# A change to a kernel

A Trainium2 kernel in raw Bass. Each change is traced through the code before it is run; then its result is given, and at the end why.

## The inputs

From the reference program:

~~~python
D_MODEL = 1024
BATCH = 1
SEQ = 4096
DEPTH = 1
CHUNK = 64
D_MIX = D_MODEL
SB_HEADS = 8
SB_HEAD_DIM = 64
SB_WIDTH = SB_HEADS * SB_HEAD_DIM
LRU_WIDTH = D_MIX - SB_WIDTH
LRU_BLOCKS = 8
LRU_BLOCK_W = LRU_WIDTH // LRU_BLOCKS
CONV_W = 4
RG_C = 8.0
Q_BLOCK = 128
N_GROUPS = 4
EXPERTS_PER_GROUP = 8
N_EXPERTS = N_GROUPS * EXPERTS_PER_GROUP
TOP_K_FINE = 2
D_EXPERT = 512
EPS = 1e-6
IN_COLS = 3 * SB_WIDTH + 2 * LRU_WIDTH
kernel_name = "hymba_stickbreak_rglru_hiermoe"
_drawn_inputs = setup_inputs
def setup_inputs(seed: int = 0) -> dict:
    key = jax.random.key(seed)
    ks = jax.random.split(key, 24)
    f32 = jnp.float32
    nrm = lambda k, shp, fan: jax.random.normal(k, shp, f32) * (fan ** -0.5)
    u_dec = jax.random.uniform(ks[10], (LRU_WIDTH,), f32, 0.9, 0.999)
    a0 = u_dec ** (1.0 / RG_C)
    lam = jnp.log(a0) - jnp.log1p(-a0)
    return {
        "x": jax.random.normal(ks[0], (BATCH, SEQ, D_MODEL), f32),
        "norm1_g": 1.0 + 0.05 * jax.random.normal(ks[1], (D_MODEL,), f32),
        "w_in": nrm(ks[2], (D_MODEL, IN_COLS), D_MODEL),
        "conv_w": nrm(ks[3], (CONV_W, LRU_WIDTH), CONV_W),
        "conv_b": 0.02 * jax.random.normal(ks[4], (LRU_WIDTH,), f32),
        "w_rgate": nrm(ks[5], (LRU_BLOCKS, LRU_BLOCK_W, LRU_BLOCK_W), LRU_BLOCK_W),
        "b_rgate": 0.02 * jax.random.normal(ks[6], (LRU_WIDTH,), f32),
        "w_igate": nrm(ks[7], (LRU_BLOCKS, LRU_BLOCK_W, LRU_BLOCK_W), LRU_BLOCK_W),
        "b_igate": 0.02 * jax.random.normal(ks[8], (LRU_WIDTH,), f32),
        "lam": lam,
        "sb_norm_g": 1.0 + 0.05 * jax.random.normal(ks[9], (SB_WIDTH,), f32),
        "lru_norm_g": 1.0 + 0.05 * jax.random.normal(ks[11], (LRU_WIDTH,), f32),
        "w_out": nrm(ks[12], (D_MIX, D_MODEL), D_MIX),
        "norm2_g": 1.0 + 0.05 * jax.random.normal(ks[13], (D_MODEL,), f32),
        "w_group": nrm(ks[14], (D_MODEL, N_GROUPS), D_MODEL),
        "b_group": 0.01 * jax.random.normal(ks[15], (N_GROUPS,), f32),
        "w_fine": nrm(ks[16], (D_MODEL, N_EXPERTS), D_MODEL),
        "b_fine": 0.01 * jax.random.normal(ks[17], (N_EXPERTS,), f32),
        "w_e_gate": nrm(ks[18], (N_EXPERTS, D_MODEL, D_EXPERT), D_MODEL),
        "w_e_up": nrm(ks[19], (N_EXPERTS, D_MODEL, D_EXPERT), D_MODEL),
        "w_e_down": nrm(ks[20], (N_EXPERTS, D_EXPERT, D_MODEL), D_EXPERT),
        "final_g": 1.0 + 0.05 * jax.random.normal(ks[21], (D_MODEL,), f32),
    }
def setup_inputs(seed=0):
    import zlib
    import numpy as np
    out = dict(_drawn_inputs(seed))
    spreads = {}
    factors = {'b_rgate': 6.326, 'b_igate': 5.089, 'b_group': 58.7, 'b_fine': 5.428}
    for name, (base, spread) in spreads.items():
        noise = np.random.default_rng([zlib.crc32(name.encode()), seed]).standard_normal(out[name].shape)
        drawn = base * np.exp(spread * noise) if base else spread * noise
        out[name] = __import__('jax').numpy.asarray(drawn.astype(out[name].dtype))
    for name, factor in factors.items():
        out[name] = (out[name] * factor).astype(out[name].dtype)
    return out
~~~

## The kernel

This version passes the check below. Parts that the changes do not touch are left out, as marked.

~~~python
from contextlib import ExitStack
import numpy as np
import concourse.bass as bass
from concourse import mybir
F32 = mybir.dt.float32
F32R = mybir.dt.float32r
BF16 = mybir.dt.bfloat16
I32 = mybir.dt.int32
U32 = mybir.dt.uint32
ALU = mybir.AluOpType
ACT = mybir.ActivationFunctionType
AX = mybir.AxisListType
P = 128
D = 1024
S = 4096
DC = D // P
GT = 512
NG = S // GT
TT = GT // P
NT = S // P
HD = 64
W_SB = 512
W_LRU = 512
NP = W_SB // P
NL = W_LRU // P
CONV = 4
# ... lines 27 to 33 left out
TOPK = 2
# ... lines 35 to 37 left out
WM = D * DE // P
LEAD = 2
PIECES = 4
MASKED = -1e30
VALID, LATER = S, 2 * S
def alloc(nc, ctx):
# ... lines 44 to 53 left out
    ps = lambda name, shape, dt=F32: ctx.enter_context(nc.psum_tensor(name, shape, dt))
    return sb, ps, sem
def hold(engine, k, semaphore, value):
    engine.wait_ge(semaphore, value)
    engine.sem_inc(k.passed, 1)
def f32(ap):
    return ap.bitcast(F32)
def constants(nc, k, io):
    with ExitStack() as ctx:
# ... lines 63 to 84 left out
        def _(sp):
            with nc.allow_non_contiguous_dma(reason="parameters of a few KB, once"):
                col = lambda v: v.rearrange("(c p) -> p c", p=P)
                for dst, src in ((k.g_norm1, io.norm1_g), (k.g_mix[:, 0:NP], io.sb_norm_g),
                                 (k.g_mix[:, NP:2 * NP], io.lru_norm_g), (k.conv_b, io.conv_b),
                                 (k.b_r, io.b_rgate), (k.b_i, io.b_igate), (k.lam, io.lam)):
                    sp.dma_start(dst[:], col(src)).then_inc(loaded, 16)
                sp.dma_start(k.conv_w[:], io.conv_w.rearrange("t (c p) -> p t c", p=P)).then_inc(loaded, 16)
            for dst, src in ((k.b_router[:, 0:NGRP], io.b_group), (k.b_router[:, NGRP:], io.b_fine)):
                sp.dma_start(dst, src.unsqueeze(0).partition_broadcast(P)).then_inc(loaded, 16)
            sp.wait_ge(loaded, 10 * 16)
        @block.vector
        def _(dve):
            dve.wait_ge(selected, 1)
            nc.vector.tensor_copy(k.ident_r[:], k.ident[:]).then_inc(filled, 1)
            dve.wait_ge(filled, 2)
class NormedGroups:
    def __init__(self, nc, k, io, sb, ps, sem, tag, normed=False):
        self.nc, self.k, self.io, self.normed = nc, k, io, normed
# ... lines 104 to 110 left out
        self.x_loaded = [sem(f"{tag}x_loaded{t}") for t in range(TT)]
# ... lines 112 to 118 left out
    def load(self, sp, G):
        for t in range(TT):
            sp.dma_start(self.x[:, t, :], self.io.x[bass.ds(G * GT + t * P, P), :]).then_inc(self.x_loaded[t], 16)
    def load_after(self, sp, G):
        hold(sp, self.k, self.transposed, G * DC + DC)
        self.load(sp, G + 1)
    def norm(self, act, G):
        nc = self.nc
        for t in range(TT):
            act.wait_ge(self.x_loaded[t], G * 16 + 16)
            if t > 0:
                act.wait_ge(self.squared, G * TT + t)
            nc.scalar.activation(self.junk[:], self.x[:, t, :], ACT.Square,
                                 accum_out=self.sumsq[:, t:t + 1]).then_inc(self.squared, 1)
        act.wait_ge(self.squared, G * TT + TT)
        nc.scalar.activation(self.rms[:], self.sumsq[:], ACT.Sqrt, scale=1.0 / D,
                             bias=self.k.eps[:]).then_inc(self.rms_ready, 1)
    def scale(self, dve, G):
        nc = self.nc
        if not self.normed:
            dve.wait_ge(self.rms_ready, G + 1)
            nc.vector.reciprocal(self.k.rinv[:, bass.ds(G * TT, TT)], self.rms[:]).then_inc(self.rinv_ready, 1)
            dve.wait_ge(self.rinv_ready, G + 1)
        for t in range(TT):
            if self.normed:
                dve.wait_ge(self.x_loaded[t], G * 16 + 16)
            nc.vector.tensor_scalar(self.x[:, t, :], self.x[:, t, :], self.k.rinv[:, bass.ds(G * TT + t, 1)], None,
                                    ALU.mult).then_inc(self.x_scaled, 1)
    def transpose(self, pe, G, c):
        nc = self.nc
        if c == 0:
            pe.wait_ge(self.x_scaled, G * TT + TT)
        pe.wait_ge(self.lo_ready, G * DC + c + 1)
        for t in range(TT):
            last = nc.tensor.transpose(self.tr[c % 2][:, t * P:(t + 1) * P], self.x[:, t, c * P:(c + 1) * P],
                                       self.k.ident[:])
        last.then_inc(self.transposed, 1)
    def high(self, act, G, chunks=range(DC)):
        nc = self.nc
        for c in chunks:
            act.wait_ge(self.transposed, G * DC + c + 1)
            nc.scalar.activation(self.hi[:, c, :], self.tr[c % 2][:], ACT.Copy,
                                 scale=self.k.g_norm1[:, c:c + 1]).then_inc(self.hi_ready, 1)
    def low(self, dve, G, chunks=range(DC)):
        nc = self.nc
        for c in chunks:
            dve.wait_ge(self.hi_ready, G * DC + c + 1)
            nc.vector.scalar_tensor_tensor(self.lo[:, c, :], self.tr[c % 2][:], self.k.g_norm1[:, c:c + 1],
                                           f32(self.hi[:, c, :]), ALU.mult, ALU.subtract).then_inc(self.lo_ready, 1)
    def product(self, pe, G, bank, weights, col, chunks):
        nc = self.nc
        for c in chunks:
            pe.wait_ge(self.lo_ready, G * DC + c + 3)
            for n, (w, u) in enumerate(((weights.hi, self.hi), (weights.hi, self.lo), (weights.lo, self.hi))):
# ... lines 173 to 181 stand in the diff
                last = self.product(pe, G, bank, weights, col, [c])
                if c == DC - 1:
                    last.then_inc(done, 1)
            if c + 2 < DC:
                self.transpose(pe, G, c + 2)
class SplitWeights:
    def __init__(self, nc, src, cols, sb, sem, tag, gain=None):
        self.nc, self.src, self.gain = nc, src, gain
        self.hi = sb(tag + "w_hi", [P, DC, cols], F32R)
        self.lo = sb(tag + "w_lo", [P, DC, cols], F32R)
        self.raw = sb(tag + "w_raw", [P, 2, cols])
# ... lines 193 to 202 left out
    def high(self, act, chunks=range(DC)):
        for c in chunks:
            act.wait_ge(self.arrived[c % 2], 16 * (c // 2 + 1))
            self.nc.scalar.activation(self.hi[:, c, :], self.raw[:, c % 2, :], ACT.Copy,
                                      scale=self.factor(c)).then_inc(self.high_ready, 1)
    def low(self, dve, chunks=range(DC)):
        for c in chunks:
            dve.wait_ge(self.high_ready, c + 1)
            self.nc.vector.scalar_tensor_tensor(self.lo[:, c, :], self.raw[:, c % 2, :], self.factor(c),
                                                f32(self.hi[:, c, :]), ALU.mult, ALU.subtract).then_inc(self.low_ready, 1)
def first_high(act, weights, ug):
    for c in range(DC):
        weights.high(act, [c])
        ug.high(act, 0, [c])
def first_low(dve, weights, ug):
    for c in range(DC):
        weights.low(dve, [c])
        ug.low(dve, 0, [c])
def qkv(nc, k, io):
    with ExitStack() as outer:
        sb, ps, sem = alloc(nc, outer)
        weights = SplitWeights(nc, io.w_in[:, 0:3 * W_SB], 3 * W_SB, sb, sem, "qkv_")
        with ExitStack() as ctx:
            sb, ps, sem = alloc(nc, ctx)
            ug = NormedGroups(nc, k, io, sb, ps, sem, "qkv_")
            out = [ps(f"qkv_out{i}", [P, GT]) for i in range(4)]
            dv_tr = [ps(f"qkv_dv_tr{i}", [P, GT]) for i in range(2)]
            st_hi = [sb(f"qkv_st_hi{i}", [P, GT], F32R) for i in range(4)]
            st_lo = [sb(f"qkv_st_lo{i}", [P, GT], F32R) for i in range(4)]
            v = sb("qkv_v", [P, NP, GT + 1])
            dv = sb("qkv_dv", [P, NP, GT])
            st_dv = [sb(f"qkv_st_dv{i}", [P, GT]) for i in range(2)]
            v_done = sem("qkv_v_done")
            v_copied = sem("qkv_v_copied")
            v_zeroed = sem("qkv_v_zeroed")
            dv_ready = sem("qkv_dv_ready")
            v_carried = sem("qkv_v_carried")
            dv_transposed = sem("qkv_dv_transposed")
            dv_staged = sem("qkv_dv_staged")
            dv_stored = [sem(f"qkv_dv_stored{i}") for i in range(2)]
            qk_done = sem("qkv_qk_done")
            qk_high = sem("qkv_qk_high")
# ... lines 245 to 304 stand in the diff
                    nc.vector.tensor_tensor(dv[:, j, :], v[:, j, 0:GT], v[:, j, 1:GT + 1],
                                            ALU.subtract).then_inc(dv_ready, 1)
                    nc.vector.tensor_copy(k.v_last[:, bass.ds(G * TT + j * NT, TT)], v[:, j, P::P])
                    dve.wait_ge(dv_ready, G * NP + j + 1)
# ... lines 309 to 318 stand in the diff
                dve.wait_ge(v_zeroed, 1)
                dve.sem_inc(v_carried, NP)
                dve.sem_inc(ug.lo_ready, 2)
                dve.sem_inc(qk_low, 4)
                dve.sem_inc(dv_transposed, NP)
# ... lines 324 to 349 stand in the diff
                    sp.sem_inc(s, 32)
                for s in dv_stored:
                    sp.sem_inc(s, 16)
                ug.load(sp, 0)
                weights.load(sp)
                with sp.Fori(0, NG - 1) as G:
                    sp_group(sp, G, False)
                sp_group(sp, NG - 1, True)
                for s in qk_stored:
                    sp.wait_ge(s, 32 * (2 * NG + 1))
                for s in dv_stored:
                    sp.wait_ge(s, 16 * (2 * NG + 1))
def lru(nc, k, io):
    with ExitStack() as outer:
        sb, ps, sem = alloc(nc, outer)
        weights = SplitWeights(nc, io.w_in[:, 3 * W_SB:], 2 * W_LRU, sb, sem, "lru_")
        gates = sb("lru_gates", [P, 2, NL, P])
        slope = sb("lru_slope", [P, NL])
        neg_slope = sb("lru_neg_slope", [P, NL])
        with ExitStack() as ctx:
# ... lines 370 to 372 left out
            exp_ready, step, slope_ready = sem("lru_exp_ready"), sem("lru_step"), sem("lru_slope_ready")
            ug = NormedGroups(nc, k, io, sb, ps, sem, "lru_", normed=True)
            out = [ps(f"lru_out{i}", [P, GT]) for i in range(4)]
            gate_out = [ps(f"lru_gate_out{i}", [P, GT]) for i in range(2)]
            H = CONV - 1
            xl = sb("lru_xl", [P, NL, GT + H])
            xc = sb("lru_xc", [P, 2, NL, GT])
            gelu = sb("lru_gelu", [P, NL, GT])
# ... lines 381 to 387 left out
            x_done = sem("lru_x_done")
            x_copied = sem("lru_x_copied")
            x_carried = sem("lru_x_carried")
            g_done = sem("lru_g_done")
            g_ready = sem("lru_g_ready")
            conv_step = sem("lru_conv_step")
            xc_ready = sem("lru_xc_ready")
            gate_done = sem("lru_gate_done")
            r_ready = sem("lru_r_ready")
            i_ready = sem("lru_i_ready")
# ... lines 398 to 406 left out
            out_ready = sem("lru_out_ready")
# ... lines 408 to 410 left out
            def sp_group(sp, G, last):
                if not last:
                    ug.load_after(sp, G)
            def sp_stores(sp, G):
                for j in range(NL):
                    hold(sp, k, out_ready, G * NL + j + NL + 1)
                    sp.dma_start(io.mix_t[W_SB + j * P:W_SB + (j + 1) * P, bass.ds(G * GT, GT)],
                                 sq[:, j, :]).then_inc(stored[j], 16)
            @block.sync
            def _(sp):
                for s in stored:
                    sp.sem_inc(s, 16)
                ug.load(sp, 0)
                sp.wait_ge(cleared, 1)
                for n, src in enumerate((io.w_rgate, io.w_igate)):
                    for half in range(2):
                        lanes = slice(64 * half, 64 * half + 64)
                        sp.dma_start(gates[lanes, n, :, 64 * half:64 * half + 64],
                                     src.rearrange("(j half) c d -> half c j d", half=2)[half]).then_inc(gates_loaded, 16)
                weights.load(sp)
                sp_group(sp, 0, False)
                with sp.Fori(1, NG - 1) as G:
                    sp_group(sp, G, False)
                    sp_stores(sp, G - 1)
                sp_stores(sp, NG - 2)
# ... lines 436 to 477 stand in the diff
                    nc.scalar.activation(a[:, j, :], r[:, j, :], ACT.Exp, scale=slope[:, j:j + 1]).then_inc(a_ready, 1)
# ... lines 479 to 484 stand in the diff
            @block.scalar
            def _(act):
# ... lines 487 to 504 stand in the diff
                                            k.conv_b[:, j:j + 1], ALU.mult, ALU.add).then_inc(conv_step, 1)
                    for n, tap in enumerate(range(H - 1, -1, -1)):
                        dve.wait_ge(conv_step, (G * NL + j) * H + n + 1)
                        last_step = nc.vector.scalar_tensor_tensor(
                            xc[:, (n + 1) % 2, j, :], xl[:, j, tap:tap + GT], k.conv_w[:, tap, j:j + 1],
                            xc[:, n % 2, j, :], ALU.mult, ALU.add)
# ... lines 511 to 527 stand in the diff
                    dve.wait_ge(out_ready, G * NL + j + 1)
                    nc.vector.tensor_tensor_scan(h[:, j, :], a[:, j, :], sq[:, j, :], state[:, j:j + 1],
                                                 ALU.mult, ALU.add).then_inc(h_ready, 1)
                for j in range(NL):
# ... lines 532 to 537 stand in the diff
                    count[0] += 1
                    instruction.then_inc(step, 1)
                    dve.wait_ge(step, count[0])
                link(nc.vector.tensor_scalar(w[:], k.lam[:], -1.0, None, ALU.mult))
                link(nc.vector.tensor_tensor(relu[:], k.lam[:], w[:], ALU.max))
                dve.wait_ge(exp_ready, 1)
                link(nc.vector.tensor_scalar(w[:], e[:], 2.0, None, ALU.add))
# ... lines 545 to 557 left out
                dve.sem_inc(slope_ready, 1)
            @block.vector
            def _(dve):
                dve_slope(dve)
                nc.vector.memset(xl[:], 0.0).then_inc(zeroed, 1)
                nc.vector.memset(state[:], 0.0).then_inc(zeroed, 1)
                dve.wait_ge(zeroed, 2)
                dve.sem_inc(x_carried, NL)
                dve.sem_inc(state_ready, NL)
                dve.sem_inc(ug.lo_ready, 2)
                dve.sem_inc(g_ready, NL)
                dve.sem_inc(out_ready, NL)
                dve.sem_inc(r_ready, 1)
                dve.sem_inc(i_ready, 1)
                dve.sem_inc(th_ready, NL)
                dve.sem_inc(h_ready, NL)
                dve.sem_inc(in_ready, NL)
# ... lines 575 to 589 stand in the diff
                with pool.Fori(0, NG) as G:
                    for j in range(NL):
                        pool.wait_ge(a_ready, G * NL + j + 1)
                        pool.wait_ge(stored[j], G * 16 + 16)
                        nc.gpsimd.tensor_tensor(sq[:, j, :], a[:, j, :], a[:, j, :], ALU.mult).then_inc(sq_ready, 1)
                    for j in range(NL):
# ... lines 596 to 598 left out
def attention(nc, k, io):
    units = [(G, c) for G in range(NG - 1, -1, -1) for c in range(G, -1, -1)]
# ... lines 601 to 603 left out
    scale = HD ** -0.5
    with ExitStack() as ctx:
# ... lines 606 to 608 left out
        dv = sb("att_dv", [P, NT, P])
        stay = sb("att_stay", [P, 4, 2 * GT])
        R = sb("att_R", [P, 3, 2, TT, GT])
        RT = sb("att_RT", [P, 2, 4, TT, 2, HD])
        stage = sb("att_stage", [P, 2, GT])
        z = [ps(f"att_z{i}", [P, 2 * GT]) for i in range(2)]
        rt = [ps(f"att_rt{half}", [P, 2, TT, HD]) for half in range(2)]
        out = [ps(f"att_out{i}", [P, GT]) for i in range(2)]
        chunk_loaded = [sem(f"att_chunk_loaded{g}") for g in range(NG)]
# ... lines 618 to 630 left out
        def bank_of(G):
            return (NG - 1 - G) % 2
        def load_pair(sp, hp, g, pairs):
            cols = slice(g * GT, (g + 1) * GT)
            for dst, src in pairs:
                sp.dma_start(f32(dst[:, cols]), src[bass.ds(hp * P, P), cols]).then_inc(chunk_loaded[g], 16)
        def load_queries(sp, hp, g):
            load_pair(sp, hp, g, ((q_hi, io.q_hi), (q_lo, io.q_lo)))
        def load_keys(sp, hp, g):
            load_pair(sp, hp, g, ((k_hi, io.k_hi), (k_lo, io.k_lo)))
            cols = slice(g * GT, (g + 1) * GT)
            sp.dma_start(dv[:, g * TT:(g + 1) * TT, :],
                         io.dv[cols, bass.ds(hp * P, P)].rearrange("(t p) c -> p t c", p=P)).then_inc(chunk_loaded[g], 16)
        @block.sync
        def _(sp):
            for g in range(NG - 1, -1, -1):
                load_keys(sp, 0, g)
                load_queries(sp, 0, g)
            with sp.Fori(1, NP) as hp:
                for g in range(NG - 1, -1, -1):
                    hold(sp, k, av_done, 4 + (hp - 1) * K + 4 * (units.index((g, g)) + 1))
# ... lines 652 to 695 left out
        def values(pe, hp, step):
            G, c, s = unit_of(step)
            if c == G and s == 0:
                pe.wait_ge(out_copied, hp * NG + (NG - 1 - G) + 1)
# ... lines 700 to 727 left out
        def sigmoids(act, hp, step):
            G, c, s = unit_of(step)
            act.wait_ge(z_done, hp * 2 * K + 2 * step + 2)
            act.wait_ge(scanned, hp * 2 * K + 2 * step + 2)
            width = keys_of(c, G, s)
            pair = lambda tile: tile.rearrange("p (h n) -> p h n", h=2)[:, :, 0:width]
            done = nc.scalar.activation(pair(stay[:, step % 4, :]), pair(z[step % 2][:]), ACT.Sigmoid, scale=-scale)
            done.then_inc(stay_ready, 1)
        def turned(act, hp, step):
            G, c, s = unit_of(step)
            first = query_start(c, G, s) // P
            for half in range(2):
# ... lines 740 to 742 left out
                nc.scalar.activation(RT[:, :, s, first:, half, :], rt[half][:, :, first:, :], ACT.Copy).then_inc(rt_copied[half], 1)
        def results(act, hp, step):
# ... lines 745 to 749 left out
            act.wait_ge(stored[bank_of(G)], hp * 16 * (NG // 2) + 16 * (j // 2) + 16)
            for qt in range(TT):
                cols = slice(qt * P, (qt + 1) * P)
                done = nc.scalar.activation(stage[:, bank_of(G), cols], out[bank_of(G)][:, cols], ACT.Identity,
                                            bias=k.v_last[:, bass.ds(hp * NT + G * TT + qt, 1)])
            done.then_inc(out_copied, 1)
            act.wait_ge(out_copied, 2 + hp * NG + j + 1)
# ... lines 757 to 767 left out
        def _(act):
# ... lines 769 to 771 left out
            for s in stored:
                act.wait_ge(s, 16 * (NP * NG // 2 + 1))
# ... lines 774 to 803 left out
def mix(nc, k, io):
    with ExitStack() as outer:
        sb, ps, sem = alloc(nc, outer)
        weights = SplitWeights(nc, io.w_out, D, sb, sem, "mix_", gain=k.g_mix)
        with ExitStack() as ctx:
# ... lines 809 to 858 left out
            def load(sp, G, t):
# ... lines 860 to 862 left out
                sp.dma_start(x[:, t, :], io.x[bass.ds(T * P, P), :]).then_inc(x_loaded[t], 16)
            def sp_group(sp, G, first, last):
                for t in range(RING):
# ... lines 866 to 870 left out
                    sp.dma_start(io.h[bass.ds(T * P, P), :], h[:, t, :]).then_inc(stored[t], 16)
                    sp.dma_start(io.u2[bass.ds(T * P, P), :], u2[:, t, :]).then_inc(stored[t], 16)
            @block.sync
            def _(sp):
# ... lines 875 to 885 left out
                for s in stored:
                    sp.wait_ge(s, 32 * (NG + 1))
# ... lines 888 to 911 left out
            def pe_group(pe, G, first, last):
                for t in range(RING):
                    T = G * RING + t
                    before = not (first and t == 0)
                    pe.wait_ge(sq2_ready, T + 3)
                    pe.wait_ge(rms_ready, T + 1)
                    for half in range(2):
                        for c in range(NP // 2):
                            end = nc.tensor.matmul(sums[:, half:half + 1], sq2[:, t % 2, half * NP // 2 + c, :], k.ones[:],
                                                   start=(c == 0), stop=(c == NP // 2 - 1))
                    end.then_inc(sums_done, 1)
                    pe.wait_ge(lo_ready, T + 1)
                    for half in range(2):
                        if not before:
                            pe.wait_ge(weights.low_ready, (half + 1) * DC // 2)
                        for n in range(2):
                            pe.wait_ge((half_ready, h_ready)[half], T * 2 + n + 1)
                            for c in range(half * NP, half * NP + NP):
                                for m, (a, w) in enumerate(((hi, weights.hi), (lo, weights.hi), (hi, weights.lo))):
                                    end = nc.tensor.matmul(half_out[half][n][:], a[:, t, c, :],
                                                           w[:, c, n * GT:(n + 1) * GT],
                                                           start=(c == half * NP and m == 0),
                                                           stop=(c == half * NP + NP - 1 and m == 2))
                            end.then_inc((first_done, second_done)[half], 1)
                        if half == 0 and before:
                            pe_transposes(pe, T - 1, (t - 1) % RING)
                    if before:
                        pe_logits(pe, T - 1, (t - 1) % RING)
# ... lines 940 to 945 left out
            def act_inputs(act, G, t):
# ... lines 947 to 949 left out
                nc.scalar.activation(hi[:, t, :, :], raw[:, t, :, :], ACT.Copy).then_inc(hi_ready, 1)
# ... lines 951 to 958 left out
            def act_group(act, G, first, last):
                for t in range(RING):
                    T = G * RING + t
                    act.wait_ge(sums_done, T + 3)
                    act.wait_ge(rinv_ready, T + 1)
                    nc.scalar.activation(rms[:], sums[:], ACT.Sqrt, scale=1.0 / W_SB, bias=k.eps[:]).then_inc(rms_ready, 1)
                    if t < RING - 1:
                        act_inputs(act, G, t + 1)
                    elif not last:
                        act_inputs(act, G + 1, 0)
                    if not (first and t == 0):
                        act_u2_t(act, T - 1, (t - 1) % RING)
                    act.wait_ge(h_ready, T * 2 + 4)
                    act.wait_ge(rms2_ready, T + 1)
                    act.wait_ge(squared, T + 1)
                    nc.scalar.activation(junk[:], h[:, t, :], ACT.Square, accum_out=sum2[:]).then_inc(squared, 1)
                    act.wait_ge(squared, T + 2)
                    act.wait_ge(rinv2_ready, T + 1)
                    nc.scalar.activation(rms2[:], sum2[:], ACT.Sqrt, scale=1.0 / D, bias=k.eps[:]).then_inc(rms2_ready, 1)
# ... lines 978 to 987 left out
            def dve_logits(dve, T):
                dve.wait_ge(logits_done, T + 3)
                nc.vector.tensor_tensor(k.logits[:, bass.ds(T * NR, NR)], logits[:], k.b_router[:], ALU.add).then_inc(logits_ready, 1)
            def dve_group(dve, G, first, last):
                for t in range(RING):
# ... lines 993 to 999 left out
                    for n in range(2):
                        cols = slice(n * GT, (n + 1) * GT)
# ... lines 1002 to 1008 left out
                    for n in range(2):
                        cols = slice(n * GT, (n + 1) * GT)
# ... lines 1011 to 1033 left out
class ExpertWeights:
# ... lines 1035 to 1052 left out
    def high(self, act, m, e):
        act.wait_ge(self.loaded[m], e * 16 + 16)
        for i in range(PIECES):
            cols = slice(i * WM // PIECES, (i + 1) * WM // PIECES)
            self.nc.scalar.activation(self.hi[:, m, cols], self.raw[:, m, cols], ACT.Copy).then_inc(self.high_ready[m], 1)
    def low(self, engine, m, e, pieces=range(PIECES)):
        for i in pieces:
            cols = slice(i * WM // PIECES, (i + 1) * WM // PIECES)
            engine.wait_ge(self.high_ready[m], e * PIECES + i + 1)
            engine.tensor_tensor(self.lo[:, m, cols], self.raw[:, m, cols], f32(self.hi[:, m, cols]),
                                 ALU.subtract).then_inc(self.low_ready[m], 1)
# ... lines 1064 to 1068 left out
def route(nc, k, io):
    with ExitStack() as ctx:
# ... lines 1071 to 1080 left out
        top, first = [small(f"top{i}") for i in range(TOPK)], [small(f"first{i}") for i in range(TOPK)]
# ... lines 1082 to 1116 left out
        weights = k.weights
# ... lines 1118 to 1164 left out
        def _(dve):
# ... lines 1166 to 1170 left out
            def done(sem_ready):
# ... lines 1172 to 1270 left out
def experts(nc, k, io):
    with ExitStack() as ctx:
        sb, ps, sem = alloc(nc, ctx)
        weights = k.weights
# ... lines 1275 to 1294 left out
        gate_done, up_done = sem("ex_gate_done"), sem("ex_up_done")
# ... lines 1296 to 1304 left out
        squared, rms_ready, rinv_ready, out_ready = (sem("ex_" + n) for n in ("squared", "rms_ready", "rinv_ready", "out_ready"))
# ... lines 1306 to 1318 left out
        def _(pool):
            def x_index(T):
                nc.gpsimd.tensor_copy(index["x"][:], k.ids[:, 0, bass.ds(T, 1)]).then_inc(index_ready, 1)
            def gather_x():
                pool.indirect_dma_start(out=xg[:], out_offset=None, in_=io.u2,
                                        in_offset=bass.IndirectOffsetOnAxis(ap=index["x"][:], axis=0)).then_inc(gathered, 16)
# ... lines 1325 to 1346 left out
                nc.gpsimd.tensor_copy(index["first"][:], k.ids[:, 1, bass.ds(T, 1)]).then_inc(first_index_ready, 1)
# ... lines 1348 to 1509 left out
        def add_results(dve, T):
            dve.wait_ge(h_gathered, T * 16)
            for n in range(2):
                cols = slice(n * GT, (n + 1) * GT)
# ... lines 1514 to 1562 left out
        k.weights = ExpertWeights(nc, k, io, sb, sem)
# ... lines 1564 to 1569 left out
    io.q_hi, io.q_lo = scratch("q_hi", [W_SB, S]), scratch("q_lo", [W_SB, S])
    io.k_hi, io.k_lo = scratch("k_hi", [W_SB, S]), scratch("k_lo", [W_SB, S])
    io.dv = scratch("dv", [S, W_SB])
    io.mix_t = scratch("mix_t", [D, S])
    io.h = scratch("h", [S, D])
    io.u2 = scratch("u2", [S, D])
# ... lines 1576 to 1583 left out
        k.ident, k.ident_r, k.ident_bf = sb("ident", [P, P]), sb("ident_r", [P, P], F32R), sb("ident_bf", [P, P], BF16)
        k.before, k.ones_bf, k.ones = sb("before", [P, P], BF16), sb("ones_bf", [P, P], BF16), sb("ones", [P, 1])
# ... lines 1586 to 1606 left out
def kernel(**inputs):
# ... lines 1608 to 1610 left out
    io, arrays = Names(), {}
# ... lines 1612 to 1618 left out
        io.__dict__[name] = ap
    io.out = nc.dram_tensor("out", (batch * S, D), F32, kind="ExternalOutput").ap()
# ... lines 1621 to 1623 left out
~~~

## The check

Each version is built for the chip and then run in the instruction-level simulator with its race detector on. The run must end, and the outputs must be finite and agree with the reference within bounds. A version can fail by a data race, a semaphore race, a deadlock, NaN or inf, wrong values, a read of memory that it has not written, or a refusal by the build. The simulator fills memory that was never written with NaN and refuses most reads of bytes that still belong to an earlier tile.

## Change 1, to the kernel above

~~~diff
--- before.py
+++ after.py
@@ -173,9 +173,10 @@
                 last = nc.tensor.matmul(bank[:], w[:, c, col:col + P], u[:, c, :],
                                         start=(c == 0 and n == 0), stop=(c == DC - 1 and n == 2))
         return last
-    def leading_products(self, pe, G, banks, weights, cols, done):
+    def first_transposes(self, pe, G):
         self.transpose(pe, G, 0)
         self.transpose(pe, G, 1)
+    def leading_products(self, pe, G, banks, weights, cols, done):
         for c in range(DC):
             pe.wait_ge(weights.low_ready, c + 1)
             for bank, col in zip(banks, cols):
@@ -245,60 +246,80 @@
             qk_low = sem("qkv_qk_low")
             qk_stored = [sem(f"qkv_qk_stored{i}") for i in range(4)]
             block = ctx.enter_context(nc.Block())
+            def pe_dv(pe, G, j):
+                pe.wait_ge(dv_ready, G * NP + j + 1)
+                pe.wait_ge(dv_staged, G * NP + j + 1)
+                for b in range(TT):
+                    last = nc.tensor.transpose(dv_tr[j % 2][:, b * P:(b + 1) * P],
+                                               dv[:, j, b * P:(b + 1) * P], k.ident[:])
+                last.then_inc(dv_transposed, 1)
+            def pe_group(pe, G, last):
+                pe.wait_ge(qk_low, G * 8 + LEAD)
+                ug.leading_products(pe, G, out[:LEAD], weights, [2 * W_SB + j * P for j in range(LEAD)], v_done)
+                for j in range(LEAD, NP):
+                    pe.wait_ge(qk_low, G * 8 + j + 1)
+                    ug.product(pe, G, out[j], weights, 2 * W_SB + j * P, range(DC)).then_inc(v_done, 1)
+                for j in range(NP):
+                    pe.wait_ge(v_copied, G * NP + j + 1)
+                    ug.product(pe, G, out[j], weights, j * P, range(DC)).then_inc(qk_done, 1)
+                    if j > 0:
+                        pe_dv(pe, G, j - 1)
+                for j in range(NP):
+                    pe.wait_ge(qk_low, G * 8 + j + 5)
+                    if j < NP - 1:
+                        ug.product(pe, G, out[j], weights, W_SB + j * P, range(DC)).then_inc(qk_done, 1)
+                    else:
+                        ug.product(pe, G, out[j], weights, W_SB + j * P, range(DC // 2))
+                        if not last:
+                            ug.first_transposes(pe, G + 1)
+                        ug.product(pe, G, out[j], weights, W_SB + j * P, range(DC // 2, DC)).then_inc(qk_done, 1)
+                    if j == 0:
+                        pe_dv(pe, G, NP - 1)
             @block.tensor
             def _(pe):
-                with pe.Fori(0, NG) as G:
-                    pe.wait_ge(qk_low, G * 8 + LEAD)
-                    ug.leading_products(pe, G, out[:LEAD], weights, [2 * W_SB + j * P for j in range(LEAD)], v_done)
-                    for j in range(LEAD, NP):
-                        pe.wait_ge(qk_low, G * 8 + j + 1)
-                        ug.product(pe, G, out[j], weights, 2 * W_SB + j * P, range(DC)).then_inc(v_done, 1)
-                    for j in range(NP):
-                        pe.wait_ge(v_copied, G * NP + j + 1)
-                        ug.product(pe, G, out[j], weights, j * P, range(DC)).then_inc(qk_done, 1)
-                    for j in range(NP):
-                        pe.wait_ge(dv_ready, G * NP + j + 1)
-                        pe.wait_ge(dv_staged, G * NP + j + 1)
-                        for b in range(TT):
-                            last = nc.tensor.transpose(dv_tr[j % 2][:, b * P:(b + 1) * P],
-                                                       dv[:, j, b * P:(b + 1) * P], k.ident[:])
-                        last.then_inc(dv_transposed, 1)
-                    for j in range(NP):
-                        pe.wait_ge(qk_low, G * 8 + j + 5)
-                        ug.product(pe, G, out[j], weights, W_SB + j * P, range(DC)).then_inc(qk_done, 1)
+                ug.first_transposes(pe, 0)
+                with pe.Fori(0, NG - 1) as G:
+                    pe_group(pe, G, False)
+                pe_group(pe, NG - 1, True)
             def split_high(act, G, m):
                 act.wait_ge(qk_done, G * 8 + m + 1)
                 act.wait_ge(qk_stored[m % 4], G * 64 + (m // 4) * 32 + 32)
                 nc.scalar.activation(st_hi[m % 4][:], out[m % 4][:], ACT.Copy).then_inc(qk_high, 1)
-            def act_group(act, G, last):
+            def stage_dv(act, G, j):
+                act.wait_ge(dv_transposed, G * NP + j + NP + 1)
+                act.wait_ge(dv_stored[j % 2], G * 32 + (j // 2) * 16 + 16)
+                nc.scalar.activation(st_dv[j % 2][:], dv_tr[j % 2][:], ACT.Copy).then_inc(dv_staged, 1)
+            def act_group(act, G, first, last):
+                if not first:
+                    ug.high(act, G, range(2, DC))
                 for j in range(NP):
                     act.wait_ge(v_done, G * NP + j + 1)
                     act.wait_ge(v_carried, G * NP + j + 1)
                     nc.scalar.activation(v[:, j, 1:GT + 1], out[j][:], ACT.Copy).then_inc(v_copied, 1)
                     if j == 1 and not last:
                         ug.norm(act, G + 1)
-                for m in range(4):
+                for m in range(7):
                     split_high(act, G, m)
-                for j in range(NP):
-                    act.wait_ge(dv_transposed, G * NP + j + NP + 1)
-                    act.wait_ge(dv_stored[j % 2], G * 32 + (j // 2) * 16 + 16)
-                    nc.scalar.activation(st_dv[j % 2][:], dv_tr[j % 2][:], ACT.Copy).then_inc(dv_staged, 1)
-                for m in range(4, 8):
-                    split_high(act, G, m)
+                    if 0 < m <= NP:
+                        stage_dv(act, G, m - 1)
                 if not last:
-                    ug.high(act, G + 1)
+                    ug.high(act, G + 1, range(2))
+                split_high(act, G, 7)
             @block.scalar
             def _(act):
                 ug.norm(act, 0)
                 first_high(act, weights, ug)
-                with act.Fori(0, NG - 1) as G:
-                    act_group(act, G, False)
-                act_group(act, NG - 1, True)
+                act_group(act, 0, True, False)
+                with act.Fori(1, NG - 1) as G:
+                    act_group(act, G, False, False)
+                act_group(act, NG - 1, False, True)
             def split_low(dve, G, m):
                 dve.wait_ge(qk_high, G * 8 + m + 1)
                 nc.vector.tensor_tensor(st_lo[m % 4][:], out[m % 4][:], f32(st_hi[m % 4][:]),
                                         ALU.subtract).then_inc(qk_low, 1)
-            def dve_group(dve, G, last):
+            def dve_group(dve, G, first, last):
+                if not first:
+                    ug.low(dve, G, range(2, DC))
                 for j in range(NP):
                     dve.wait_ge(v_copied, G * NP + j + 1)
                     dve.wait_ge(dv_transposed, G * NP + j + 1)
@@ -309,10 +330,11 @@
                     nc.vector.tensor_copy(v[:, j, 0:1], v[:, j, GT:GT + 1]).then_inc(v_carried, 1)
                     if j == 1 and not last:
                         ug.scale(dve, G + 1)
-                for m in range(8):
+                for m in range(7):
                     split_low(dve, G, m)
                 if not last:
-                    ug.low(dve, G + 1)
+                    ug.low(dve, G + 1, range(2))
+                split_low(dve, G, 7)
             @block.vector
             def _(dve):
                 nc.vector.memset(v[:], 0.0).then_inc(v_zeroed, 1)
@@ -324,26 +346,27 @@
                 dve.sem_inc(dv_staged, 2)
                 ug.scale(dve, 0)
                 first_low(dve, weights, ug)
-                with dve.Fori(0, NG - 1) as G:
-                    dve_group(dve, G, False)
-                dve_group(dve, NG - 1, True)
+                dve_group(dve, 0, True, False)
+                with dve.Fori(1, NG - 1) as G:
+                    dve_group(dve, G, False, False)
+                dve_group(dve, NG - 1, False, True)
             def store_qk(sp, G, m):
                 dst_hi, dst_lo = (io.q_hi, io.q_lo) if m < 4 else (io.k_hi, io.k_lo)
                 hold(sp, k, qk_low, G * 8 + m + 5)
                 rows = slice((m % 4) * P, (m % 4 + 1) * P)
                 sp.dma_start(dst_hi[rows, bass.ds(G * GT, GT)], f32(st_hi[m % 4][:])).then_inc(qk_stored[m % 4], 16)
                 sp.dma_start(dst_lo[rows, bass.ds(G * GT, GT)], f32(st_lo[m % 4][:])).then_inc(qk_stored[m % 4], 16)
+            def store_dv(sp, G, j):
+                hold(sp, k, dv_staged, G * NP + j + 3)
+                dst = io.dv[bass.ds(G * GT, GT), j * P:(j + 1) * P].rearrange("(b p) c -> p b c", p=P)
+                sp.dma_start(dst, st_dv[j % 2][:].rearrange("p (b c) -> p b c", b=TT)).then_inc(dv_stored[j % 2], 16)
             def sp_group(sp, G, last):
                 if not last:
                     ug.load_after(sp, G)
-                for m in range(4):
+                for m in range(8):
                     store_qk(sp, G, m)
-                for j in range(NP):
-                    hold(sp, k, dv_staged, G * NP + j + 3)
-                    dst = io.dv[bass.ds(G * GT, GT), j * P:(j + 1) * P].rearrange("(b p) c -> p b c", p=P)
-                    sp.dma_start(dst, st_dv[j % 2][:].rearrange("p (b c) -> p b c", b=TT)).then_inc(dv_stored[j % 2], 16)
-                for m in range(4, 8):
-                    store_qk(sp, G, m)
+                    if 0 < m <= NP:
+                        store_dv(sp, G, m - 1)
             @block.sync
             def _(sp):
                 for s in qk_stored:
@@ -436,42 +459,78 @@
                 sp_stores(sp, NG - 1)
                 for s in stored:
                     sp.wait_ge(s, 16 * (NG + 1))
+            def pe_gates(pe, G, j):
+                pe.wait_ge(xc_ready, G * NL + j + 1)
+                for n, free in enumerate((r_ready, i_ready)):
+                    pe.wait_ge(free, G * NL + j + 1)
+                    nc.tensor.matmul(gate_out[n][:], gates[:, n, j, :], xc[:, 1, j, :],
+                                     start=True, stop=True).then_inc(gate_done, 1)
+            def pe_group(pe, G, last):
+                pe.wait_ge(g_ready, G * NL + LEAD)
+                ug.leading_products(pe, G, out[:LEAD], weights, [j * P for j in range(LEAD)], x_done)
+                for j in range(LEAD, NL):
+                    pe.wait_ge(g_ready, G * NL + j + 1)
+                    ug.product(pe, G, out[j], weights, j * P, range(DC)).then_inc(x_done, 1)
+                for j in range(NL):
+                    pe.wait_ge(x_copied, G * NL + j + 1)
+                    ug.product(pe, G, out[j], weights, W_LRU + j * P, range(DC // 2))
+                    if j in (1, 2):
+                        pe_gates(pe, G, 2 * j - 1)
+                    if j == NL - 1 and not last:
+                        ug.first_transposes(pe, G + 1)
+                    ug.product(pe, G, out[j], weights, W_LRU + j * P, range(DC // 2, DC)).then_inc(g_done, 1)
+                    if j in (0, 1):
+                        pe_gates(pe, G, 2 * j)
             @block.tensor
             def _(pe):
                 pe.wait_ge(gates_loaded, 64)
-                with pe.Fori(0, NG) as G:
-                    pe.wait_ge(g_ready, G * NL + LEAD)
-                    ug.leading_products(pe, G, out[:LEAD], weights, [j * P for j in range(LEAD)], x_done)
-                    for j in range(LEAD, NL):
-                        pe.wait_ge(g_ready, G * NL + j + 1)
-                        ug.product(pe, G, out[j], weights, j * P, range(DC)).then_inc(x_done, 1)
-                    for j in range(NL):
-                        pe.wait_ge(x_copied, G * NL + j + 1)
-                        ug.product(pe, G, out[j], weights, W_LRU + j * P, range(DC)).then_inc(g_done, 1)
-                    for j in range(NL):
-                        pe.wait_ge(xc_ready, G * NL + j + 1)
-                        for n, free in enumerate((r_ready, i_ready)):
-                            pe.wait_ge(free, G * NL + j + 1)
-                            nc.tensor.matmul(gate_out[n][:], gates[:, n, j, :], xc[:, 1, j, :],
-                                             start=True, stop=True).then_inc(gate_done, 1)
-            def act_middle(act, G):
-                for j in range(NL):
-                    act.wait_ge(x_done, G * NL + j + 1)
-                    act.wait_ge(x_carried, G * NL + j + 1)
-                    nc.scalar.activation(xl[:, j, H:], out[j][:], ACT.Copy).then_inc(x_copied, 1)
-                for j in range(NL):
-                    act.wait_ge(g_done, G * NL + j + 1)
-                    act.wait_ge(out_ready, G * NL + j + 1)
-                    nc.scalar.activation(gelu[:, j, :], out[j][:], ACT.Gelu_apprx_tanh).then_inc(g_ready, 1)
+                ug.first_transposes(pe, 0)
+                with pe.Fori(0, NG - 1) as G:
+                    pe_group(pe, G, False)
+                pe_group(pe, NG - 1, True)
+            def copy_x(act, G, j):
+                act.wait_ge(x_done, G * NL + j + 1)
+                act.wait_ge(x_carried, G * NL + j + 1)
+                nc.scalar.activation(xl[:, j, H:], out[j][:], ACT.Copy).then_inc(x_copied, 1)
+            def sigmoids(act, G):
                 for j in range(NL):
                     act.wait_ge(gate_done, G * 2 * NL + 2 * j + 1)
+                    act.wait_ge(out_ready, G * NL + j + 1)
                     nc.scalar.activation(r[:, j, :], gate_out[0][:], ACT.Sigmoid,
                                          bias=k.b_r[:, j:j + 1]).then_inc(r_ready, 1)
                     act.wait_ge(gate_done, G * 2 * NL + 2 * j + 2)
                     act.wait_ge(in_ready, G * NL + j + 1)
                     nc.scalar.activation(ig[:, j, :], gate_out[1][:], ACT.Sigmoid,
                                          bias=k.b_i[:, j:j + 1]).then_inc(i_ready, 1)
-            def act_tail(act, G):
+            def gelu_of(act, G, j):
+                act.wait_ge(g_done, G * NL + j + 1)
+                act.wait_ge(out_ready, G * NL + j + 1)
+                nc.scalar.activation(gelu[:, j, :], out[j][:], ACT.Gelu_apprx_tanh).then_inc(g_ready, 1)
+            def act_group(act, G, first, last):
+                if not first:
+                    ug.high(act, G, range(2, DC))
+                for j in (0, 1):
+                    copy_x(act, G, j)
+                if not first:
+                    decays(act, G - 1)
+                copy_x(act, G, 2)
+                if not first:
+                    roots(act, G - 1)
+                copy_x(act, G, 3)
+                sigmoids(act, G)
+                if first:
+                    act.wait_ge(slope_ready, 1)
+                if last:
+                    decays(act, G)
+                    roots(act, G)
+                    for j in range(NL):
+                        gelu_of(act, G, j)
+                else:
+                    for j in range(NL - 1):
+                        gelu_of(act, G, j)
+                    ug.high(act, G + 1, range(2))
+                    gelu_of(act, G, NL - 1)
+            def decays(act, G):
                 for j in range(NL):
                     act.wait_ge(r_ready, G * NL + j + 2)
                     act.wait_ge(h_ready, G * NL + j + 1)
@@ -479,6 +538,7 @@
                     act.wait_ge(in_ready, G * NL + j + 1)
                     nc.scalar.activation(th[:, j, :], r[:, j, :], ACT.Tanh,
                                          scale=neg_slope[:, j:j + 1]).then_inc(th_ready, 1)
+            def roots(act, G):
                 for j in range(NL):
                     act.wait_ge(m2_ready, G * NL + j + 1)
                     nc.scalar.activation(th[:, j, :], th[:, j, :], ACT.Sqrt).then_inc(m_ready, 1)
@@ -487,18 +547,12 @@
                 act.wait_ge(step, 2)
                 nc.scalar.activation(e[:], relu[:], ACT.Exp, scale=-1.0).then_inc(exp_ready, 1)
                 first_high(act, weights, ug)
-                act_middle(act, 0)
-                act.wait_ge(slope_ready, 1)
+                act_group(act, 0, True, False)
                 with act.Fori(1, NG - 1) as G:
-                    ug.high(act, G)
-                    act_tail(act, G - 1)
-                    act_middle(act, G)
-                ug.high(act, NG - 1)
-                act_tail(act, NG - 2)
-                act_middle(act, NG - 1)
-                act_tail(act, NG - 1)
-            def dve_middle(dve, G, last):
-                for j in range(NL):
+                    act_group(act, G, False, False)
+                act_group(act, NG - 1, False, True)
+            def convolve(dve, G, blocks):
+                for j in blocks:
                     dve.wait_ge(x_copied, G * NL + j + 1)
                     dve.wait_ge(ix_ready, G * NL + j + 1)
                     nc.vector.tensor_scalar(xc[:, 0, j, :], xl[:, j, H:H + GT], k.conv_w[:, H, j:j + 1],
@@ -511,17 +565,17 @@
                         last_step.then_inc(conv_step if tap else xc_ready, 1)
                     dve.wait_ge(xc_ready, G * NL + j + 1)
                     nc.vector.tensor_copy(xl[:, j, 0:H], xl[:, j, GT:GT + H]).then_inc(x_carried, 1)
-                if not last:
-                    ug.scale(dve, G + 1)
+            def gated_inputs(dve, G):
                 for j in range(NL):
                     dve.wait_ge(i_ready, G * NL + j + 2)
                     nc.vector.tensor_tensor(ig[:, j, :], ig[:, j, :], xc[:, 1, j, :], ALU.mult).then_inc(ix_ready, 1)
-            def dve_tail(dve, G):
+            def factors(dve, G):
                 for j in range(NL):
                     dve.wait_ge(th_ready, G * NL + j + NL + 1)
                     dve.wait_ge(sq_ready, G * NL + j + 1)
                     nc.vector.scalar_tensor_tensor(th[:, j, :], sq[:, j, :], 1.0, th[:, j, :], ALU.add,
                                                    ALU.mult).then_inc(m2_ready, 1)
+            def recurrence(dve, G):
                 for j in range(NL):
                     dve.wait_ge(in_ready, G * NL + j + NL + 1)
                     dve.wait_ge(state_ready, G * NL + j + 1)
@@ -532,6 +586,20 @@
                     dve.wait_ge(h_ready, G * NL + j + NL + 1)
                     nc.vector.tensor_copy(state[:, j:j + 1], h[:, j, GT - 1:GT]).then_inc(state_ready, 1)
                     nc.vector.tensor_tensor(sq[:, j, :], h[:, j, :], gelu[:, j, :], ALU.mult).then_inc(out_ready, 1)
+            def dve_group(dve, G, first, last):
+                if not first:
+                    ug.low(dve, G, range(2, DC))
+                convolve(dve, G, (0, 1))
+                if not first:
+                    factors(dve, G - 1)
+                convolve(dve, G, (2, 3))
+                if not first:
+                    recurrence(dve, G - 1)
+                if not last:
+                    ug.scale(dve, G + 1)
+                gated_inputs(dve, G)
+                if not last:
+                    ug.low(dve, G + 1, range(2))
             def dve_slope(dve):
                 count = [0]
                 def link(instruction):
@@ -575,15 +643,12 @@
                 dve.sem_inc(ix_ready, NL)
                 ug.scale(dve, 0)
                 first_low(dve, weights, ug)
-                dve_middle(dve, 0, False)
+                dve_group(dve, 0, True, False)
                 with dve.Fori(1, NG - 1) as G:
-                    ug.low(dve, G)
-                    dve_tail(dve, G - 1)
-                    dve_middle(dve, G, False)
-                ug.low(dve, NG - 1)
-                dve_tail(dve, NG - 2)
-                dve_middle(dve, NG - 1, True)
-                dve_tail(dve, NG - 1)
+                    dve_group(dve, G, False, False)
+                dve_group(dve, NG - 1, False, True)
+                factors(dve, NG - 1)
+                recurrence(dve, NG - 1)
             @block.gpsimd
             def _(pool):
                 nc.gpsimd.memset(gates[:], 0.0).then_inc(cleared, 1)
~~~

### Trace

1. Hunks in order.
 - `leading_products` loses its first two transposes to `first_transposes` (`tr[0]`, `tr[1]`, `transposed`).
 - qkv PE: `pe_dv` is interleaved with the q/k products, and the last k product is split at chunk 4 around `first_transposes(G + 1)`.
 - qkv ACT and DVE: chunks 0 and 1 of `hi`/`lo` for G+1 come before split 7, chunks 2..7 at the next group's start.
 - qkv SP: `store_dv` is interleaved with `store_qk`.
 - lru PE: gate products go inside the gelu products, and transposes go inside the last.
 - lru ACT: order becomes copies, decays and roots of G-1, sigmoids, gelus. The last group runs `decays(G)`, `roots(G)`, then the gelus. Sigmoid gains an `out_ready` wait.
 - lru DVE: convolve, factors and recurrence are interleaved; the last factors and recurrence are a tail.

2. Early transposes. `transpose` waits `lo_ready >= G*DC + c + 1`. For G+1=1: c=0 needs 9 and c=1 needs 10. `lo_ready` starts at 2 and is 10 after `low(0, 7)`, so both banks are free. `x_scaled >= 8` comes from `ug.scale(dve, 1)` at j=1 of the v loop, before the k products. No cycle.

3. Does `high(G+1, range(2))` overwrite `hi[:, 0:2]` while PE reads it? It waits `transposed >= (G+1)*8 + c + 1`. Those transposes follow chunks 0..3 of the last product, and the Trainium skill's TensorE page states that MATMULs start and complete in program order. The rest of that product reads only chunks 4..7. `lo` follows through `hi_ready`. Chunks 2..7 follow transposes issued after the entire product. Closed for qkv and for lru, whose last gelu product is split the same way.

4. Split accumulation. `start=(c == 0 and n == 0)` fires in the first half and `stop` in the second. The intervening outputs go to `tr` or `gate_out`, separate tensors from `out[j]`. The skill's PSUM page clears bits only in the written bank, so `out[3]` keeps its partial sum.

5. qkv banks. `qk_low` starts at 4. PE at G=1 waits 10, so six splits are done, m=5 included, and `out[0]`, `out[1]` are free. j=2 waits 11 (m=6), j=3 waits 12 (m=7). Split 7 follows `high`/`low` of chunks 0 and 1. PE needs chunk 2 only at `lo_ready` 13, after it has completed the product behind split 7. No deadlock.

6. dv path. PE issues dv 0, 1, 2 after q products 1, 2, 3, and dv 3 after k product 0. ACT stages dv 0..3 after splits 1..4. `pe_dv(2)` waits `dv_staged >= G*4 + 3`, initial 2, so stage 0 of this group: done after split 1. `stage_dv(2)` waits `dv_stored[0] >= G*32 + 32`, which is `store_dv(0)`, issued after `store_qk(1)`; `split_low(1)` does not wait for stage 2. `pe_dv(3)` needs stage 1, done after split 2. The final counts 16*17 and 32*17 still match.

7. lru middle trip, G=3. ACT copies x0 and x1; DVE convolves 0 and 1, then `factors(2)` wait for `decays(2)`, which ACT issues next. The squares of G=2 need `stored` of G=1, from SP's previous trip. ACT copies x2 and runs `roots(2)` after `m2_ready`. It then copies x3, so DVE convolves 2 and 3 and runs `recurrence(2)`. Sigmoid j waits `out_ready >= 3*4 + j + 1`, initial 4, so output j of G=2. That DVE work precedes `gated_inputs(3)` and needs no sigmoid of G=3. No cycle.

8. Gates. PE order is 0, 1, 2, 3. Gate j waits `r_ready` and `i_ready >= G*4 + j + 1`, initial 1, so sigmoid j-1 has freed each single bank. `xc_ready` 3 comes from convolve 3. `xc` is rewritten only after `ix_ready >= G*4 + j + 1`, initial 4, which follows `i_ready` and so PE's gate reads.

9. `gelu` across ordinary groups. The reader is `nc.vector.tensor_tensor(sq[:, j, :], h[:, j, :], gelu[:, j, :], ALU.mult)` in `recurrence`. Its printed waits are `in_ready`, `state_ready`, `out_ready >= G*NL + j + 1` and `h_ready`. None is `g_ready`. What orders it behind the gelu write? For G=3, gelu 0..3 are on ACT in group 3, and `decays(3)`, `roots(3)` come in group 4. The recurrence is held by `in_ready`, behind the roots through the factors they produce. ACT is a strict FIFO in the skill's queue account, and the preceding writes sit in front of the roots. The chain holds for G=0..6.

10. Last group, G=7. ACT runs
 `decays(act, G)`
 `roots(act, G)`
 `for j in range(NL): gelu_of(act, G, j)`.
 The gelu writes now follow the roots. DVE, after `gated_inputs(7)`, runs `factors(dve, 7)` and `recurrence(dve, 7)`. Values: `in_ready >= 33..36`, `state_ready >= 29..32`, `out_ready >= 29..32`, then `h_ready >= 33..36`. `in_ready` is raised once th, rooted by ACT, has been used. The `out_ready` values 29..32 are the outputs of G=6. `h_ready` is DVE's own scan. `state_ready` is DVE's own copy. All can be met with no gelu of G=7 complete.

11. Could another chain cover it? `g_ready` of group 7 would be 33..36. PE's waits on it peak at `7*4 + 4 = 32`, the gelus of group 6, and PE has no later group. `gelu_of` waits `out_ready >= 29 + j`, which protects the old readers of G=6 only. The Pool lines 596-598 that produce the scan input are left out, but their evident operands are `ig` and `th`; neither depends on gelu 7. The old order placed the gelus in `act_middle(act, NG - 1)` ahead of `act_tail(act, NG - 1)`, which gave the missing order. It is gone.

12. Is the access pair real? ACT writes `gelu[:, j, :]`, 512 columns on 128 partitions, from `out[j]`. DVE reads the same 512 columns in the final outputs. After `roots(7, 3)` ACT goes straight to the gelus while Pool and DVE proceed by `m_ready` and `in_ready`. The four scans may give ACT time to finish, so the values could come out right, but timing is not a wait. This does not close.

13. Remaining places. r and `h` may share bytes in the left-out lines 381-387; the new `out_ready` wait in `sigmoids` covers that. `ig` is rewritten after `in_ready >= G*4 + j + 1`. SP loads x(G+1) before storing G-1 and DVE scales after it, so nothing stalls. No new tensor or space appears.

14. Weighing. The qkv counts close and the lru steady state closes. The one open pair is the last group's gelu write on ACT against the DVE read in `recurrence(dve, NG - 1)`, unordered on every schedule by the printed waits. The forecast is that the race detector reports it, with no deadlock beforehand. The remaining doubt is an unseen wait in the Pool lines.

Verdict before the run: it fails with a data race (chance of passing: 8 in 100).

### Result

The version failed with a data race.

~~~text
RaceCondition: Single-core race (core 0)
READ(lru_gelu) without proper synchronization with prior op WRITE(lru_gelu) which is Activation instruction #534, but this READ is only synchronized with Activation instructions through #533.
Prior Instruction I-3218 : ACT Activation wait:S[lru_out_ready]>=29 out=[dt.float32@lru_gelu_set:[[2048, 128], [1, 512]]] in=[dt.float32@lru_out0_set:[[512, 128], [1, 512]], 0, 1, 0] func=ActivationFunctionType.Gelu_apprx_tanh  update:S[lru_g_ready]++1
Current Instruction I-3785 : DVE TensorTensor out=[dt.float32@lru_sq_set:[[2048, 128], [1, 512]]] in=[dt.float32@lru_r_set:[[2048, 128], [1, 512]], dt.float32@lru_gelu_set:[[2048, 128], [1, 512]]] op=AluOpType.mult  update:S[lru_out_ready]++1
~~~

## Trying a fix

Step 10 found this: ACT #534, waiting `lru_out_ready` >= 29, is `gelu_of(7, 0)`; DVE's `sq` product I-3785 is ordered only through #533, the last root. The product needs its own gelu count, `g_ready` >= `G * NL + j + NL + 1`, keeping the new ACT order.

~~~diff
--- before.py
+++ after.py
@@ -586,4 +586,5 @@
                     dve.wait_ge(h_ready, G * NL + j + NL + 1)
                     nc.vector.tensor_copy(state[:, j:j + 1], h[:, j, GT - 1:GT]).then_inc(state_ready, 1)
+                    dve.wait_ge(g_ready, G * NL + j + NL + 1)
                     nc.vector.tensor_tensor(sq[:, j, :], h[:, j, :], gelu[:, j, :], ALU.mult).then_inc(out_ready, 1)
             def dve_group(dve, G, first, last):
~~~

`g_ready` starts at 4, so gelus of G=7 raise it to 33..36, the counts the four products now await. Those gelus need only `g_done` and outputs of G=6, so no cycle forms; in earlier groups the gelus precede the roots. All later increments come from ACT in order, so no semaphore race is expected. No space is added. The small risk left is a fault hidden behind this one, in the final stores. Chance of passing: 91 in 100.

The patched version passed the check.

The pass confirms that the missing gelu count was the fault; the patched version was not run on a chip. It cures: DVE now awaits the write it reads. The forecast's "Those gelus need only `g_done` and outputs of G=6" omits that they also sit behind the roots on ACT, which need `factors(dve, NG - 1)`, issued earlier. The new ACT order stays: product j awaits only the gelus up to j, and in groups 0 to 6 the wait adds no order that the roots did not already give. Putting the last gelus before `decays(act, G)` should also mend it, by the chain of the earlier groups; that was not run.

## Why change 1 failed

The rule comes from the code and the message: the DVE read of `gelu` needs a wait that covers the ACT write of the same bytes. Before the change the `in_ready` wait covered it, because the write stood ahead of the roots on ACT and the recurrence was held behind those roots.

On a chip, the architecture page calls unsynchronised access by two engines a real hazard: a late gelu would leave group 6 values in the product. Whether timing hides this was not run.

The trace in hindsight. The forecast was right, by the real cause. Steps 9 to 11 decided it: they list the recurrence's waits and show that in the last group "The gelu writes now follow the roots".

Steps 10 and 11 rested on the left-out Pool lines for how `in_ready` is raised, and step 11 guessed their operands. The message settles that no wait there covered the gelu. Step 13's doubt over shared bytes is settled too: the message shows the `h` operand in `lru_r_set`. The pass of the patched version supports the closures in steps 2 to 8 for the simulator.

To carry over. When instructions on an engine's queue are reordered, in the last group of a software pipeline or elsewhere, recheck each buffer whose reader had no wait of its own and was ordered only because the write came earlier on an engine queue than another awaited instruction.
